# A change to a kernel

A Trainium2 kernel in Tile. Each change is traced through the code before it is run; then its result is given, and at the end why.

## The inputs

From the reference program:

~~~python
D_MODEL = 2048
BATCH = 1
SEQ = 256
DEPTH = 1
DEC_BATCH = 8
DEC_SEQ = 4
PAST_LEN = 2048
PAGE_SIZE = 128
HEAD_DIM = 128
HEADS_PER_GROUP = 4
GROUPS = ((128, 1), (512, 4), (2048, 16))
N_GROUPS = 3
N_ATT_HEADS = N_GROUPS * HEADS_PER_GROUP
ATT_WIDTH = N_ATT_HEADS * HEAD_DIM
ATT_OUT = HEADS_PER_GROUP * HEAD_DIM
BAND = 128
ATT_SCALE = HEAD_DIM ** -0.5
Q_BLOCK = 128
D_CONV = D_MODEL
CONV_W = 3
D_FF = 5632
LN_EPS = 1e-5
ALPHA = (2.0 * DEPTH) ** 0.25
BETA = (8.0 * DEPTH) ** -0.25
kernel_name = 'hybrid_shortconv_dilated_swa_convffn_step'
_drawn_inputs = setup_inputs
def setup_inputs(seed: int = 0) -> dict:
    key = jax.random.key(seed)
    ks = jax.random.split(key, 24)
    f32 = jnp.float32
    def nrm(k, shape, scale):
        return jax.random.normal(k, shape, f32) * scale
    col_scale = jnp.concatenate([jnp.full((sz,), sc, f32) for sz, sc in
                                 zip(_proj_sizes(), (BETA, 1.0, 1.0, 1.0, 1.0, BETA, 1.0, 1.0))])
    w_in = nrm(ks[0], (D_MODEL, sum(_proj_sizes())), D_MODEL ** -0.5) * col_scale
    kv_shape = lambda win: (DEC_BATCH, min(win, PAST_LEN), 2, HEADS_PER_GROUP, HEAD_DIM)
    return {
        'x_prompt': nrm(ks[1], (BATCH, SEQ, D_MODEL), 1.0),
        'x_sample': nrm(ks[2], (DEC_BATCH, DEC_SEQ, D_MODEL), 1.0),
        'state_conv_mix': nrm(ks[3], (DEC_BATCH, CONV_W - 1, D_CONV), 1.0),
        'cache_kv0': nrm(ks[4], kv_shape(GROUPS[0][0]), 1.0),
        'cache_kv1': nrm(ks[5], kv_shape(GROUPS[1][0]), 1.0),
        'cache_kv2': nrm(ks[6], kv_shape(GROUPS[2][0]), 1.0),
        'state_conv_ffn': nrm(ks[7], (DEC_BATCH, CONV_W - 1, D_FF), 1.0),
        'w_in': w_in,
        'w_conv_mix': nrm(ks[8], (CONV_W, D_CONV), CONV_W ** -0.5),
        'w_branch_a': nrm(ks[9], (D_CONV, D_MODEL), BETA * D_CONV ** -0.5),
        'w_branch_b': nrm(ks[10], (ATT_OUT, D_MODEL), BETA * ATT_OUT ** -0.5),
        'w_out': nrm(ks[11], (D_MODEL, D_MODEL), BETA * D_MODEL ** -0.5),
        'ln1_g': 1.0 + nrm(ks[12], (D_MODEL,), 0.02),
        'ln1_b': nrm(ks[13], (D_MODEL,), 0.02),
        'w_up': nrm(ks[14], (D_MODEL, 2 * D_FF), BETA * D_MODEL ** -0.5),
        'w_conv_ffn': nrm(ks[15], (CONV_W, D_FF), CONV_W ** -0.5),
        'w_down': nrm(ks[16], (D_FF, D_MODEL), BETA * D_FF ** -0.5),
        'ln2_g': 1.0 + nrm(ks[17], (D_MODEL,), 0.02),
        'ln2_b': nrm(ks[18], (D_MODEL,), 0.02),
    }
def setup_inputs(seed=0):
    import zlib
    import numpy as np
    out = dict(_drawn_inputs(seed))
    spreads = {}
    factors = {'ln1_g': 7.991, 'ln1_b': 7.592, 'ln2_g': 8.015, 'ln2_b': 8.047}
    for name, (base, spread) in spreads.items():
        noise = np.random.default_rng([zlib.crc32(name.encode()), seed]).standard_normal(out[name].shape)
        drawn = base * np.exp(spread * noise) if base else spread * noise
        out[name] = __import__('jax').numpy.asarray(drawn.astype(out[name].dtype))
    for name, factor in factors.items():
        out[name] = (out[name] * factor).astype(out[name].dtype)
    return out
~~~

## The kernel

This version passes the check below. Parts that the changes do not touch are left out, as marked.

~~~python
import math
from contextlib import ExitStack
import numpy as np
import concourse.bass as bass
import concourse.tile as tile
from concourse import mybir
from concourse._compat import with_exitstack
F32 = mybir.dt.float32
F32R = mybir.dt.float32r
AF = mybir.ActivationFunctionType
ALU = mybir.AluOpType
AX = mybir.AxisListType
PSUM = bass.MemoryType.PSUM
P = 128
D = 2048
KD = D // P
SEQ = 256
NB, NT = 8, 4
NS = NB * NT
T = SEQ + NS
H = T // 2
HG = H + 1
HX = 2 * HG + 2
FF = 5632
KF = FF // P
HK = KD // 2
THIRDS = (8, 16, 8, 12)
NG, NH = 3, 4
DIL = (1, 4, 16)
BAND = 128
SCALE = P**-0.5
EPS = 1e-5
ALPHA = 2.0**0.25
UW = SEQ + 2 + NB * (NT + 2)
YW = UW - 2
BIG = 1e30
SW = NG * P + NG * NS
NC = 4
NI = SEQ // NC
NW = P // NC
NQ = P // 32
N_NEW = NT + NG - 1
MB = 1 + 2 + 2
SLOPE = [[float(np.float32(2.0 ** (-8.0 * (g * NH + j + 1) / (NG * NH)))) for j in range(NH)] for g in range(NG)]
C_ID = 0
C_SB = C_ID + P
C_BM = C_SB + SW
C_TM = C_BM + NB * NS
C_M0 = C_TM + NT
C_M1 = C_M0 + NG * P
C_W = C_M1 + NG * 2 * P
R_WCM = 0
R_WCF = R_WCM + KD * 3
R_LN = R_WCF + KF * 3
R_SM = R_LN + 4 * KD
R_SF = R_SM + KD * 2 * NB
R_W = R_SF + KF * 2 * NB
NB_QKV = 3 * NG * NH
N_CT = 18
N_REST = 48
N_PIECE = 2
N_WARM = 16
PACE = 12, 13
LATER = 3
N_MOVES = 7
N_MOVES_TWO = 9
N_LATE = 3
N_PAUSE = 5
SUM_R = 0, 1, 2, 3
SUM_ALL = 15, 4, 5, 6, 7, 12, 13, 14
AHEAD = 5
PLAIN = range(8, 12)
PLAIN_DVE = 8
OUT_ORDER = (0, 1), (1, 1), (8, 1), (2, 1), (3, 1), (9, 1), (15, 1), (4, 2), (10, 1), (6, 2), (12, 2), (14, 1), (11, 1)
N_FILL = 6
TWO = slice(0, H), slice(H, T)
MEAN_HI, MEAN_LO, DEV_HI, DEV_LO = range(0, P, 32)
@with_exitstack
def layer_kernel(ctx: ExitStack, tc: tile.TileContext, ins, outs):
    nc = tc.nc
    pe, dve, act, pool, sp = nc.tensor, nc.vector, nc.scalar, nc.gpsimd, nc.sync
    big = ctx.enter_context(tc.tile_pool(name="big", bufs=1))
    wp = ctx.enter_context(tc.tile_pool(name="wp", bufs=3))
    wk = ctx.enter_context(tc.tile_pool(name="wk", bufs=2))
    ps = ctx.enter_context(tc.tile_pool(name="ps", bufs=5, space=PSUM))
    uid = [0]
    def nm(s):
        uid[0] += 1
        return f"{s}_{uid[0]}"
    def sb(pl, shape, tag, dt=F32, bufs=None):
        return pl.tile(shape, dt, tag=tag, name=nm(tag), bufs=bufs)
    def acc(half=H):
        return sb(ps, [P, half, 2], "acc")
    def h2(ap):
        return ap.rearrange("p (h a) -> p h a", h=2)
    def h3(ap):
        return ap.rearrange("p k (h a) -> p k h a", h=2)
    def t2(ap):
        return ap.rearrange("p (a h) -> p h a", h=2)
    def att(cols=512):
        return sb(ps, [P, cols], "att", bufs=2)
    def f32(ap):
        return ap.bitcast(F32)
    loads = [0]
    w_load = [None]
    steps_on, pause = [False], [0]
    no_sync = mybir.DependencyInfo(mybir.DependencyClass.NoSync, mybir.DependencyReason.DATA)
    def behind(i, after):
        tc.add_manual_dep(i.ins, after.ins.name, no_sync, reason="pace")
    copies = [(outs["o_rest"][n], ins["rest"][n]) for n in range(N_REST)]
    copies += [(outs["o_" + c][n], ins[c][n]) for n in range(N_CT) for c in ("ck", "cv")]
    def copy_rest(after):
        if copies:
            behind(sp.dma_start(*copies.pop()), after)
    w_split = []
    def half_block(st, k0, n):
        hi = sb(wp, [P, HK, P], "whi", F32R, bufs=4)
        lo = sb(wp, [P, HK, P], "wlo", F32R, bufs=4)
        w_split[:] = split(hi[:, :n, :], lo[:, :n, :], st[:, k0 : k0 + n, :])
        return hi, lo, n
    def weight_list():
# ... lines 122 to 138 left out
    def prepare():
        src, nk = next(w_left, (None, 0))
        if nk == 0:
            return
        st = sb(wp, [P, KD, P], "wst")
        src = src.rearrange("p (k c) -> p k c", c=P)
        loads[0] += 1
        for k0 in range(0, nk, HK if loads[0] == 1 else nk):
            k = slice(k0, k0 + (HK if loads[0] == 1 else nk))
            d = sp.dma_start(st[:, k, :], src[:, k])
        n = loads[0]
        w_load[0] = d
        if n >= 20 and n % 10 in (0, 3, 7):
            copy_rest(d)
        w_ready.append([half_block(st, k0, min(HK, nk - k0)) for k0 in range(0, nk, HK)])
    last_mm = [None]
    prompt = [None, 0]
    soon = []
    all_heads = [False]
    n_moves = [N_MOVES]
    def some_moves(n):
        for _ in range(n):
            if soon:
                soon.pop(0)()
    def prompt_step():
        some_moves(N_LATE if all_heads[0] else n_moves[0])
        if prompt[0]:
            prompt[1] -= 1
            if prompt[1] <= 0:
                prompt[1] = next(prompt[0], None)
                if prompt[1] is None:
                    prompt[0] = None
    def product(x):
        w = w_ready.pop(0)
        if not w_ready:
            prepare()
        if pause[0]:
            pause[0] -= 1
        elif steps_on[0]:
            next(steps, None)
        o = acc(x[0].shape[-1])
        mms(o, w, x)
        prompt_step()
        return o.rearrange("p a h -> p h a")
    def mms(out, w, x):
        nk = sum(n for _, _, n in w)
        k = 0
        for hi, lo, n in w:
            for c in range(n):
                xh_k, xl_k = (t[:, k].rearrange("p h a -> p a h") for t in x)
                pe.matmul(out, hi[:, c, :], xh_k, start=k == 0, stop=False)
                pe.matmul(out, hi[:, c, :], xl_k, start=False, stop=False)
                last_mm[0] = pe.matmul(out, lo[:, c, :], xh_k, start=False, stop=k == nk - 1)
                k += 1
    def split(hi, lo, src):
        return act.copy(hi, src), dve.tensor_tensor(lo, src, f32(hi), ALU.subtract)
# ... lines 195 to 198 left out
    o = sb(ps, [P, T], "acc")
    for _ in range(N_WARM):
# ... lines 201 to 213 left out
    for k0 in range(0, KD, N_PIECE):
# ... lines 215 to 223 left out
    for k0 in range(0, KD, N_PIECE):
        k = slice(k0, k0 + N_PIECE)
        h = slice(k0 % HK, k0 % HK + N_PIECE)
        parts = (
            (xh[:, k, :, :H], xl[:, k, :, :H], xs[:, k].rearrange("p k (a h) -> p k h a", h=2)),
            (w_two_hi[:, :, k], w_two_lo[k0 // HK][:, :, h], w_two[:, :, k]),
            (w_one_hi[k0 // HK][:, h], w_one_lo[k0 // HK][:, h], w_one[:, k]),
        )
# ... lines 232 to 242 left out
        for before, i in zip(row, row[1:]):
# ... lines 244 to 249 left out
        def first_w(lo, b, k):
            if b < 2:
                return w_two_lo[k // HK][:, b, k % HK] if lo else w_two_hi[:, b, k]
            return (w_one_lo if lo else w_one_hi)[k // HK][:, k % HK]
        before = None
        for k0 in range(0, KD, N_PIECE):
# ... lines 256 to 271 left out
    def pa_take(n):
        pa_at[0] += n
        return pa[:, pa_at[0] - n : pa_at[0]]
# ... lines 275 to 286 left out
    def in_q(at, n):
        return xs_flat[:, at : at + n * P].rearrange("p (b k) -> p b k", k=P)
# ... lines 289 to 314 left out
    def in_a_row(row):
        for before, i in zip(row, row[1:]):
            behind(i, before)
    def turned(out, src, n_in=P, n_out=P):
        for b in range(0, n_in, 32):
            for a in range(0, n_out, 32):
                behind(dve.transpose(out[b : b + 32, :, a : a + 32], src[a : a + 32, :, b : b + 32]), w_split[1])
            yield
    o_next = []
    def far_keys(h, g):
        at = (1 + h) * P + (g - 1) * NI
        return slice(at, at + (1 + h) * NW)
# ... lines 327 to 330 left out
            po = sb(ps, [P, SEQ], "acc")
# ... lines 332 to 347 left out
    def squares(out, src):
        behind(dve.transpose(out, src), w_split[1])
    def move(quadrants, out, src, on_dve=False):
        if len(set(quadrants)) == 1:
            pool.tensor_copy(out, src)
        elif on_dve:
            soon.append(lambda: behind(dve.tensor_copy(out, src), w_split[1]))
        else:
            soon.append(lambda: behind(act.copy(out, src), w_split[0]))
    def moved(out, src, on_dve=False):
        for a in range(0, P, 32):
            for b in range(0, P, 32):
                move((a, b), out[b : b + 32, :, a : a + 32], src[a : a + 32, :, b : b + 32], on_dve)
# ... lines 361 to 366 left out
            second = sb(ps, [P, 512], *(("att", F32, 2), ("long", F32, 1), ("acc",))[n])
# ... lines 368 to 389 left out
    def no_keys():
        pool.memset(s_half[0][:, P:].rearrange("p (g k) -> p g k", g=NG - 1)[:, :, NW:], -BIG)
    def softmax(j, s3):
# ... lines 393 to 402 left out
        for h in range(2):
# ... lines 404 to 408 left out
            dve.tensor_scalar_mul(s[h], s[h], st[:, 3:4])
    def values(vT):
        squares(v_squares[:, :2], vT[:, 0, :SEQ].rearrange("p (b k) -> p b k", b=2))
        for g in range(1, NG):
            squares(
                v_squares[:, 2:, (g - 1) * NI : g * NI].rearrange("p c (h i) -> p c h i", i=32),
                vT[:, g, :SEQ].rearrange("p (h i c) -> p c h i", h=2, c=NC),
            )
    def weights(p):
        some_moves(len(soon))
        squares(s_squares, s_all)
        moved(p, s_squares)
    def early_head(j, vT):
        values(vT)
        moved(v_three[j], v_squares)
        yield 1
# ... lines 425 to 439 left out
    def last_head(head, vT):
        s3 = score_row([head])
        softmax(head[0], s3[0])
        values(vT)
        moved(late_v, v_squares)
        yield 1
        weights(late_p)
        yield 2
        o_next.append((head[0], late_v, late_p))
    dd_all = sb(big, [P, KD * T], "dd")
    kv = dd_all[:, : 2 * 2 * NG * T].rearrange("p (b c g t) -> p b c g t", b=2, c=2, g=NG)
    sw = [dd_all[:, 2 * 2 * NG * T :], sb(wk, [P, (NB + 1) * NH * NS], "sw", bufs=1)]
# ... lines 452 to 455 left out
    halves = [dd_all[:, n : n + n_half] for n in ((MB + 2 + NC) * P, (MB + 2 + NC) * P + n_half)]
    def far_tile(tile, w, sums, b):
        n = NH // 2
        rows = slice(b * NT, (b + 1) * NT)
        for h in range(2):
            j = slice(h * n, (h + 1) * n)
            t = tile[:, h * n_half : (h + 1) * n_half]
            yield t, t, w[:, j, rows], sums[:, j, :, rows].rearrange("p j q t -> p j t q")
    def near_tile(tile, w, sums, t, b0):
        n = NB // 4
        for h in range(2):
            b = slice(b0 + h * n, b0 + (h + 1) * n)
            yield (
                halves[h], tile[:, h * n_half : (h + 1) * n_half],
                w.rearrange("p j (b t) -> p t b j", t=NT)[:, t, b],
                sums.rearrange("p j q (b t) -> p t b j q", t=NT)[:, t, b],
            )
    def weighted(part, on_act):
        out, t, w, _ = part
        n = w.shape[1], w.shape[2], P
        o, t = (a.rearrange("p (a b c) -> p a b c", a=n[0], b=n[1]) for a in (out, t))
        if on_act:
            for a in range(n[0]):
                for b in range(n[1]):
                    behind(act.activation(o[:, a, b], t[:, a, b], AF.Copy, scale=w[:, a, b : b + 1]), w_split[0])
            return
        behind(pool.tensor_tensor(o, t, w.unsqueeze(3).broadcast_to([P, *n]), ALU.mult), w_split[1])
    def folded(part):
        t, _, _, out = part
        behind(dve.tensor_reduce(
            out, t.rearrange("p (a b q c) -> p a b q c", a=out.shape[1], b=out.shape[2], c=32), AX.X, ALU.add,
            apply_transpose=True,
        ), w_split[1])
    def in_quadrants(out, src, same=None):
# ... lines 490 to 520 left out
        def by_row(t):
            return t.rearrange("p (j r) -> p j r", j=NH)
# ... lines 523 to 525 left out
        def key_spread(g):
            n_g = 1 if g == 0 else NG - 1
            src = (sw[1] if g == 0 else sw[0])[:, : n_g * n_sum].rearrange("p (g j q r) -> p g j q r", g=n_g, j=NH, q=NQ)
            out = key_parts[:, :, g : g + n_g].rearrange("p a g (j r) -> p a g j r", j=NH)
            in_quadrants(lambda to, a: out[to, a], lambda at, q: src[at, :, :, q])
        def key_sum():
            behind(
                dve.tensor_reduce(
                    by_key.rearrange("p (g r) -> p g r", g=NG), key_parts.rearrange("p a g r -> p g r a"),
                    AX.X, ALU.add,
                ), w_split[1],
            )
        def new_products(first, n):
            for k in range(first, first + n):
                g = max(0, k - NT + 1)
                o, q, new = at_new[:, k - first], q_s[:, g], k_s[:, g]
                if g == 0:
                    o, q, new = (t.rearrange("p j (b t) -> p j b t", t=NT) for t in (o, q, new))
                    new = new[:, :, :, k : k + 1].broadcast_to([P, NH, NB, NT])
                behind(pool.tensor_tensor(o, q, new, ALU.mult), w_split[1])
        def new_fold(first, n):
            behind(dve.tensor_reduce(
                by_class[:, first : first + n].rearrange("p k j -> p (k j)"),
                at_new[:, :n].rearrange("p k j r -> p (k j) r"), AX.X, ALU.add, apply_transpose=True,
            ), w_split[1])
        def new_spread():
            in_quadrants(
                lambda to, a: new_parts[to, a], lambda at, j: by_class[at, :, j],
            )
        def last_output():
            some_moves(len(soon))
            all_heads[0] = True
            row = output_row()
            in_a_row([last_mm[0]] + row)
        def by_fours(blocks):
            todo = blocks()
            return lambda: next(todo, None)
        def scores_by_row():
            yield from turned(*(t[:, : NG * P].rearrange("p (g k) -> p g k", g=NG) for t in (s, by_key)))
# ... lines 565 to 577 left out
        def weights_by_key():
            blocks = sw[1][:, : NG * P].rearrange("p (g k) -> p g k", k=P)
            for b in range(0, P, 32):
                yield from turned(sT[b : b + 32], blocks[:, :, b : b + 32], 32)
        def weights_over():
            yield from turned(w_over, w_new.unsqueeze(2).broadcast_to([P, N_NEW, P]))
        def new_keys():
            for k in range(N_NEW):
                if k < NT:
                    w = w_over[:, k].rearrange("p (j b t) -> p j b t", j=NH, t=NT)
                    v = v_s[:, :, 0].rearrange("p j (b t) -> p j b t", t=NT)[:, :, :, k : k + 1].broadcast_to(
                        [P, NH, NB, NT]
                    )
                else:
                    w, v = by_row(w_over[:, k]), v_s[:, :, 1 + k - NT]
                behind(pool.tensor_tensor(w, w, v, ALU.mult), w_split[1])
        def new_sum():
            behind(dve.tensor_reduce(o_new, w_over.rearrange("p k r -> p r k"), AX.X, ALU.add), w_split[1])
        def of_all(g):
            a, b = (t.rearrange("p j q r -> p (j q r)") for t in (sums_v[0], sums_v[g]))
            behind((dve if g == NG - 1 else pool).tensor_tensor(a, a, b, ALU.add), w_split[1])
        def spread():
            in_quadrants(
                lambda to, a: by_row(o_parts[to, a]), lambda at, q: sums_v[0][at, :, q], lambda to: by_row(o_new[to])
            )
        def output():
            behind(dve.tensor_reduce(o_s, o_parts.rearrange("p a r -> p r a"), AX.X, ALU.add), w_split[1])
            split(*(h3(t)[:, :, :, P:] for t in (ybh, ybl)), o_s.rearrange("p (j a h) -> p j h a", j=NH, h=2))
        todo = {}
        def at(n, what, *args):
            todo.setdefault(n, []).append((what, args))
        tiles = {}
        def load(which, n):
            tiles[which, n] = t = sb(wk, [P, 2048], "cache", bufs=3)
            behind(sp.dma_start(t, ins[which][n]), w_load[0])
        parts = {}
        def multiply(u, h, which, n, t):
            w, sums = (q_s, sums_k) if which == "ck" else (sT.rearrange("p g (j r) -> p g j r", j=NH), sums_v)
            if h:
                pass
            elif n < 2:
                parts[u] = list(near_tile(tiles[which, n], w[:, 0], sums[0], t, n * NB // 2))
            else:
                g, b = 1 + (n - 2) // NB, (n - 2) % NB
                parts[u] = list(far_tile(tiles[which, n], w[:, g], sums[g], b))
            weighted(parts[u][h], h == 1)
        def fold(u, h):
            folded(parts[u][h])
# ... lines 626 to 709 left out
    def conv_in(u, state):
        pool.memset(u[:, 0:2], 0.0)
        tail = u[:, SEQ + 2 :].rearrange("p (b r) -> p b r", b=NB)
        pool.tensor_copy(tail[:, :, 0:2], prm[:, state : state + 2 * NB].rearrange("p (b r) -> p b r", b=NB))
        return u[:, 2 : SEQ + 2], tail[:, :, 2:]
    def conv(u, w0):
        y = sb(wk, [P, YW], "cy", bufs=2)
        act.activation(y, u[:, :YW], AF.Copy, scale=prm[:, w0 : w0 + 1])
        for i in (1, 2):
            dve.scalar_tensor_tensor(y, u[:, i : i + YW], prm[:, w0 + i : w0 + i + 1], y, ALU.mult, ALU.add)
        return y
    def of_tokens(p, s):
        return t2(p), s.rearrange("p b (r h) -> p h b r", h=2)
    def of_halves(t):
        return t[:, :, :P], t[:, :, P:].rearrange("p h (b r) -> p h b r", b=NB)
    def last_rows(dst, u):
        pool.tensor_copy(dst[:, 0:2], u[:, SEQ : SEQ + 2])
        return pool.tensor_copy(
            dst[:, 2:].rearrange("p (b r) -> p b r", b=NB),
            u[:, SEQ + 2 :].rearrange("p (b r) -> p b r", b=NB)[:, :, NT:],
        )
    def gated(out, y, o, add=None):
        yt = y[:, SEQ : SEQ + NB * (NT + 2)].rearrange("p (b r) -> p b r", b=NB)
        for a, b, c in zip(of_halves(h2(out)), of_tokens(y[:, :SEQ], yt[:, :, 2:]), of_halves(o)):
            if add is None:
                dve.tensor_tensor(a, b, c, ALU.mult)
            elif len(a.shape) == 3:
                dve.scalar_tensor_tensor(a, c, add, b, ALU.add, ALU.mult)
            else:
                for h in range(2):
                    dve.scalar_tensor_tensor(a[:, h], c[:, h], add, b[:, h], ALU.add, ALU.mult)
# ... lines 741 to 766 left out
    for _ in steps:
# ... lines 768 to 771 left out
    for i in range(KD):
        pg = product(x)
        sg = sb(wk, [P, T], "h", bufs=2)
        act.activation(h2(sg), pg, AF.Sigmoid)
        o = product((h3(ybh), h3(ybl)))
        m = sb(wk, [P, T], "ya", bufs=2)
        dve.tensor_tensor(h2(m), h2(sg), o, ALU.mult)
        pool.tensor_tensor(m, m, ma[:, i], ALU.add)
        split(mxh[:, i], mxl[:, i], m)
    dd = sb(big, [P, KD, T], "dd")
    lw = sb(wk, [P, 7, T], "cache", bufs=3)
    def by_token(out, src):
        dve.tensor_reduce(out, src.rearrange("p (k c) -> p k c", c=32), AX.X, ALU.add, apply_transpose=True)
    def over_partitions(out, src):
        dve.transpose(
            out.rearrange("p (k c) -> p k c", c=32), src.unsqueeze(2).broadcast_to([P, src.shape[1], 32])
        )
    class Norm:
        def __init__(self, g, b, tail):
            self.g, self.b, self.tail = g, b, tail
            self.s1, self.s2, self.c = (lw[:, k] for k in range(3))
        def first(self, d):
            n = T // 32
            sums, own, p = lw[:, 3, :n], lw[:, 4, :n], lw[:, 5]
            by_token(sums, d)
            for q in range(NQ):
                act.activation(own[q * 32 : (q + 1) * 32], sums[:32], AF.Copy, scale=1.0 / 32)
            over_partitions(p, own)
            act.copy(h2(self.c) if self.tail else self.c, t2(p) if self.tail else p)
            dve.tensor_tensor(d, d, p, ALU.subtract)
        def add(self, i, d):
            last = i == KD - 1
            q = self.s2 if i == 0 else sb(wk, [P, T], "cy", bufs=2)
            for at in TWO if last and self.tail else (slice(0, T),):
                act.activation(q[:, at], d[:, at], AF.Square)
            i_sum = None
            if i == 0:
                i_sum = pool.tensor_copy(self.s1, d)
            elif not last or not self.tail:
                pool.tensor_tensor(self.s1, self.s1, d, ALU.add)
                i_sum = pool.tensor_tensor(self.s2, self.s2, q, ALU.add)
            if i == KD - 2:
                act.activation(lw[:, 3, 0:1], q[:, 0:1], AF.Abs_reciprocal_sqrt)
            if i == KD - 2 and self.tail:
                self.w = w = sb(big, [P, 4, T], "ybl", F32R)
                split(w[:, 0:2], w[:, 2:4], lw[:, 0:2])
            if last and not self.tail:
                n = 2 * T // 32
                sums, total = lw[:, 3, :n], lw[:, 5, :n]
                parts = lw[:, 4, : NQ * n].rearrange("p (a k) -> p a k", a=NQ)
                both = lw[:, 0:2].rearrange("p s t -> p (s t)")
                by_token(sums, both)
                in_quadrants(lambda to, a: parts[to, a], lambda at, q: sums[at])
                dve.tensor_reduce(total, parts.rearrange("p a k -> p k a"), AX.X, ALU.add)
                dve.tensor_scalar_mul(total, total, 1.0 / D)
                over_partitions(both, total)
                self.p1, self.p2 = self.s1, self.s2
            elif last:
                self.p1 = att(T)
                self.p2 = att(T), sb(ps, [P, T], "long", bufs=1)
                row = [last_mm[0]]
                for k in range(0, 4, 2):
                    row.append(pe.matmul(self.p1, ones_d, self.w[:, k], start=k == 0, stop=False))
                for o, at in zip(self.p2, TWO):
                    for k in range(1, 4, 2):
                        row.append(pe.matmul(o[:, :H], ones_d, self.w[:, k, at], start=k == 1, stop=False))
                row.append(pe.matmul(self.p1, f32(ones_d), d, start=False, stop=True))
                for o, at in zip(self.p2, TWO):
                    row.append(pe.matmul(o[:, :H], f32(ones_d), q[:, at], start=False, stop=True))
                in_a_row(row)
                last_mm[0] = row[-1]
            return i_sum
        def at(self, c, i):
            return prm[:, c + i : c + i + 1]
        def finish(self):
            mu, v, r, t = (lw[:, k] for k in range(3, 7))
            act.copy(mu, self.p1)
            act.activation(t, self.p1, AF.Square)
            dve.scalar_tensor_tensor(v, self.p2, EPS, t, ALU.add, ALU.subtract)
            act.activation(r, v, AF.Abs_reciprocal_sqrt)
            dve.tensor_tensor(t, r, r, ALU.mult)
            dve.scalar_tensor_tensor(t, t, -0.5, v, ALU.mult, ALU.mult)
            dve.scalar_tensor_tensor(r, t, 1.5, r, ALU.add, ALU.mult)
            dve.scalar_tensor_tensor(mu, mu, -1.0, r, ALU.mult, ALU.mult)
            self.r, self.nmr = r, mu
        def factors(self, w):
            g, b = (prm[:, c : c + KD] for c in (self.g, self.b))
            n = KD // 4
            for i in range(0, KD, n):
                k = slice(i, i + n)
                f = sb(wk, [P, n, P], "sw", F32R, bufs=1)
                pool.memset(f32(f), 0.0)
                act.activation(f[:, :, MEAN_HI], g[:, k], AF.Copy, scale=-1.0)
                act.activation(f[:, :, MEAN_LO], g[:, k], AF.Copy, scale=-1.0)
                dve.scalar_tensor_tensor(
                    f[:, :, MEAN_HI + 1], g[:, k], -1.0, f32(f[:, :, MEAN_HI]), ALU.mult, ALU.subtract
                )
                act.copy(f[:, :, DEV_HI], b[:, k])
                act.copy(f[:, :, DEV_LO], b[:, k])
                dve.tensor_tensor(f[:, :, DEV_HI + 1], b[:, k], f32(f[:, :, DEV_HI]), ALU.subtract)
                yield
                p = att(n * P).rearrange("p (k c) -> p k c", k=n)
                for _ in turned(p, f32(f)):
                    pass
                yield
                act.copy(w[:, k], p)
        def prepare(self, i, d, hi, lo):
            return act.activation(hi, d, AF.Copy, scale=self.at(self.g, i)), dve.scalar_tensor_tensor(
                lo, d, self.at(self.g, i), f32(hi), ALU.mult, ALU.subtract
            )
        def finish_out(self, dh, dl, d_plain, w, rows, d_last, g_last, y, out):
            mu, t, r = (lw[:, k] for k in range(2, 5))
            mean = self.p1
            halves = [(at, o[:, :H], o[:, H:]) for at, o in zip(TWO, self.p2)]
            in_act = [act.activation(t[:, at], mean[:, at], AF.Square) for at in TWO]
            def lower(at, src):
                return dve.tensor_tensor(rows[at : at + 32], src[at : at + 32], f32(rows[at : at + 32]), ALU.subtract)
            in_act.append(act.copy(rows[: MEAN_LO + 32], mean[: MEAN_LO + 32]))
            in_dve = [
                dve.scalar_tensor_tensor(v, v, EPS, t[:, at], ALU.add, ALU.subtract) for at, v, _ in halves
            ]
            in_dve.append(lower(MEAN_LO, mean))
            in_act += [act.activation(r0, v, AF.Abs_reciprocal_sqrt) for _, v, r0 in halves]
            in_act += [act.activation(t[:, at], r0, AF.Square) for at, _, r0 in halves]
            in_act.append(act.copy(mu, mean))
            in_dve += [
                dve.scalar_tensor_tensor(t[:, at], t[:, at], -0.5, v, ALU.mult, ALU.mult) for at, v, _ in halves
            ]
            in_dve += [
                dve.scalar_tensor_tensor(r[:, at], t[:, at], 1.5, r0, ALU.add, ALU.mult) for at, _, r0 in halves
            ]
            in_pe = [last_mm[0]]
            idle = sb(ps, [P, T], "acc")
            def fill(n):
                in_pe.extend(pe.matmul(idle, ident_r, dh[:, 0], start=True, stop=True) for _ in range(n))
            def parts(i):
                o = sb(ps, [P, T], "acc")
                if i == KD - 1:
                    in_pe.append(pe.matmul(o, g_last, d_last, start=True, stop=False))
                else:
                    in_pe.append(pe.matmul(o, ident_r, dh[:, i], start=True, stop=False))
                    in_pe.append(pe.matmul(o, ident_r, dl[:, i], start=False, stop=False))
                return o
            def product_r(i, o):
                in_dve.append(dve.tensor_tensor(y[:, i], o, r, ALU.mult))
            in_pool = []
            def on_pool(i, b, op):
                k = d_plain[:, i - PLAIN[0]]
                in_pool.append(pool.tensor_tensor(k, k, b, op))
            for i in PLAIN:
                on_pool(i, mu, ALU.subtract)
                on_pool(i, r, ALU.mult)
            def plain_on_dve(i):
                in_dve.append(dve.tensor_scalar(
                    y[:, i], d_plain[:, i - PLAIN[0]], self.at(self.g, i), self.at(self.b, i), ALU.mult, ALU.add
                ))
            early = [(i, parts(i)) for i in SUM_R]
            in_pe += [pe.matmul(o, w[:, i], rows, start=False, stop=True) for i, o in early]
            fill(N_FILL)
            dev = mean
            for n, (i, o) in enumerate(early):
                if n == 2:
                    in_dve += [dve.tensor_tensor(dev[:, at], v, r[:, at], ALU.mult) for at, v, _ in halves]
                    i_dev = act.copy(rows[DEV_HI:], dev[DEV_HI:])
                product_r(i, o)
                if n == 2:
                    plain_on_dve(PLAIN_DVE)
            in_dve.append(lower(DEV_LO, dev))
            def complete(i, o):
                in_pe.append(pe.matmul(o, w[:, i], rows, start=False, stop=True))
                product_r(i, o)
            late = [(i, parts(i)) for i in SUM_ALL[:AHEAD]]
            for o in late[: AHEAD - 1]:
                complete(*o)
            for n, i in enumerate(SUM_ALL[AHEAD:], AHEAD - 1):
                late.append((i, parts(i)))
                complete(*late[n])
            complete(*late[-1])
            for k0, n in OUT_ORDER:
                for i in range(k0, k0 + n):
                    if i in SUM_R:
                        in_act.append(act.activation(y[:, i], y[:, i], AF.Identity, bias=self.at(self.b, i)))
                        if i == SUM_R[1]:
                            in_act.append(i_dev)
                    elif i in PLAIN and i != PLAIN_DVE:
                        in_act.append(act.activation(
                            y[:, i], d_plain[:, i - PLAIN[0]], AF.Identity, bias=self.at(self.b, i),
                            scale=self.at(self.g, i),
                        ))
                sp.dma_start(out[:, k0 : k0 + n, :], y[:, k0 : k0 + n, :])
            for row in (in_act, in_dve, in_pool, in_pe):
                in_a_row(row)
    n1 = Norm(R_LN, R_LN + KD, False)
    for i in range(KD):
        o = product((h3(mxh), h3(mxl)))
        xf = sb(wk, [P, T], "h", bufs=2)
        pool.tensor_tensor(h2(xf), f32(x[0][:, i]), f32(x[1][:, i]), ALU.add)
        if i == 0:
            dve.scalar_tensor_tensor(h2(dd[:, i]), h2(xf), ALPHA, o, ALU.mult, ALU.add)
            n1.first(dd[:, i])
            for c in range(2):
                split(xh[:, :, c, H], xl[:, :, c, H], prm[:, R_LN + c * KD : R_LN + (c + 1) * KD])
        else:
            dve.scalar_tensor_tensor(xf, xf, ALPHA, n1.c, ALU.mult, ALU.subtract)
            dve.tensor_tensor(h2(dd[:, i]), h2(xf), o, ALU.add)
        act.activation(x[0][:, i], h2(dd[:, i]), AF.Copy, scale=n1.at(n1.g, i))
        dve.scalar_tensor_tensor(
            x[1][:, i], h2(dd[:, i]), n1.at(n1.g, i), f32(x[0][:, i]), ALU.mult, ALU.subtract
        )
        n1.add(i, dd[:, i])
    n1.finish()
    def normed(o):
        w = sb(wk, [P, 2], "wgb", bufs=2)
        act.copy(w, o[:, :, H])
        t = sb(wk, [P, T], "h", bufs=2)
        dve.tensor_tensor(h2(t), o[:, :, :H], h2(n1.r), ALU.mult)
        dve.scalar_tensor_tensor(t, n1.nmr, w[:, 0:1], t, ALU.mult, ALU.add)
        return h2(t), w[:, 1:2]
    cf = sb(big, [P, KF, 2 + 2 * NB], "qk_s")
    f = 0
    n2 = Norm(R_LN + 2 * KD, R_LN + 3 * KD, True)
    n2_w = sb(wk, [P, KD, P], "cache", F32R, bufs=3)
    factors = n2.factors(n2_w)
    ident_r = sb(big, [P, P], "v_s", F32R)
    act.copy(ident_r, ident)
    sums = []
    for part, nf in enumerate(THIRDS):
        gh = sb(big, [P, KD, T], "yah", F32R)
        gl = sb(big, [P, KD, T], "yal", F32R)
        for k in range(nf):
            pa = product(x_gb if part == 0 else x)
            u = sb(wk, [P, UW + 2], "u", bufs=2)
            up, us = conv_in(u[:, :UW], R_SF + f * 2 * NB)
            if part == 0:
                pa, b1 = normed(pa)
                for a, b in zip(of_tokens(up, us), of_halves(pa)):
                    act.activation(a, b, AF.Identity, bias=b1)
            else:
                for a, b in zip(of_tokens(up, us), of_halves(pa)):
                    act.copy(a, b)
            i_rows = last_rows(cf[:, f], u[:, :UW])
            y = conv(u, R_WCF + f * 3)
            act.activation(y, y, AF.Silu)
            pb = product(x_gb if part == 0 else x)
            gf = sb(wk, [P, T], "ya", bufs=2)
            if part == 0:
                gated(gf, y, *normed(pb))
            else:
                gated(gf, y, pb)
            last_split = split(gh[:, k], gl[:, k], gf)
            f += 1
            if part == 1:
                next(factors, None)
            if part == 0:
                for i in range(k * KD // nf, (k + 1) * KD // nf):
                    with tc.issue_after(i_rows.ins):
                        pool.tensor_tensor(dd[:, i], dd[:, i], n1.r, ALU.mult)
                        pool.tensor_tensor(dd[:, i], dd[:, i], n1.nmr, ALU.add)
                    act.activation(dd[:, i], dd[:, i], AF.Identity, bias=n1.at(n1.b, i), scale=n1.at(n1.g, i))
        if f == KF:
            sp.dma_start(outs["o_cf"].rearrange("p (k r) -> p k r", k=KF), cf)
        if f == KF:
            dh, dl = (sb(big, [P, KD, T], n, F32R) for n in ("xh", "xl"))
            n2_rows = sb(big, [P, T], "ybh", F32R)
            pool.memset(f32(n2_rows[DEV_HI:]), 0.0)
            g_last = sb(wk, [P, P], "ya", bufs=2)
            act.activation(g_last, ident, AF.Copy, scale=n2.at(n2.g, KD - 1))
            d_plain = sb(wk, [P, len(PLAIN), T], "sw", bufs=1)
        for i in range(KD):
            o = product((h3(gh), h3(gl)))
            if part == 0:
                for i_x, *before in zip(split(x[0][:, i], x[1][:, i], h2(dd[:, i])), last_split, w_split):
                    for b in before:
                        behind(i_x, b)
                dve.scalar_tensor_tensor(h2(dd[:, i]), h2(dd[:, i]), ALPHA, o, ALU.mult, ALU.add)
            elif f < KF:
                dve.tensor_tensor(h2(dd[:, i]), h2(dd[:, i]), o, ALU.add)
            else:
                if i > 0:
                    i_c = pool.tensor_tensor(dd[:, i], dd[:, i], n2.c, ALU.subtract)
                    if i > 2:
                        behind(i_c, sums[i - 3])
                by_sum = i not in PLAIN
                d = sb(wk, [P, T], "h", bufs=2) if by_sum else d_plain[:, i - PLAIN[0]]
                for a in (slice(0, H // 2), slice(H // 2, H)) if i == KD - 1 else (slice(0, H),):
                    dve.tensor_tensor(
                        d.rearrange("p (a h) -> p a h", h=2)[:, a], dd[:, i].rearrange("p (h a) -> p a h", h=2)[:, a],
                        o.rearrange("p h a -> p a h")[:, a], ALU.add,
                    )
                if i == 0:
                    n2.first(d)
                sums.append(n2.add(i, d))
                if by_sum and i < KD - 1:
                    n2.prepare(i, d, dh[:, i], dl[:, i])
    yf = sb(big, [P, KD, T], "yah")
    y_out = outs["o_y"].rearrange("p (k t) -> p k t", k=KD)
    n2.finish_out(dh, dl, d_plain, n2_w, n2_rows, d, g_last, yf, y_out)
def _constants():
    c = np.zeros((P, C_W), np.float32)
    c[:, C_ID : C_ID + P] = np.eye(P)
    for g in range(NG):
        for qb, base in ((0, C_M0), (1, C_M1)):
            nk = P * (qb + 1)
            dist = qb * P + np.arange(P)[:, None] - np.arange(nk)[None, :]
            ok = (dist >= 0) & (dist % DIL[g] == 0) & (dist <= BAND * DIL[g])
            c[:, base + g * nk : base + (g + 1) * nk] = np.where(ok, dist, BIG)
    slopes = np.array(SLOPE, np.float64)
    row = np.arange(P)
    rj, rb, rt = row // NS, row % NS // NT, row % NT
    for g in range(NG):
        i = np.arange(P)
        if g == 0:
            dist = P + rt[:, None] - i[None, :]
            ok = dist <= BAND
        else:
            dist = np.broadcast_to(DIL[g] * (P - i)[None, :], (P, P))
            ok = np.ones((P, P), bool)
        v = -slopes[g][rj][:, None] * dist / SCALE
        c[:, C_SB + g * P : C_SB + (g + 1) * P] = np.where(ok, v, -BIG)
        kb, kt = np.arange(NS) // NT, np.arange(NS) % NT
        dist = rt[:, None] - kt[None, :]
        ok = (rb[:, None] == kb[None, :]) & ((dist >= 0) if g == 0 else (dist == 0))
        v = -slopes[g][rj][:, None] * dist * DIL[g] / SCALE
        c[:, C_SB + NG * P + g * NS : C_SB + NG * P + (g + 1) * NS] = np.where(ok, v, -BIG)
    bm = (np.arange(NB)[:, None] == (np.arange(NS) // NT)[None, :]).astype(np.float32)
    c[:, C_BM : C_BM + NB * NS] = bm.reshape(1, -1)
    c[:, C_TM : C_TM + NT] = rt[:, None] == np.arange(NT)[None, :]
    return c
def _blocks(w, order=None):
    k, n = w.shape
    b = w.reshape(k // P, P, n // P, P).transpose(2, 1, 0, 3)
    if order is not None:
        b = b[order]
    return np.ascontiguousarray(b).reshape(-1, P, k)
def _by_feature(a, k):
    a = a.reshape(-1, k, P)
    return a.transpose(2, 1, 0).reshape(P, -1)
def _shapes():
    return {
        "o_y": (P, KD * T),
        "o_k": (NH, P, NG * T),
        "o_v": (NH, P, NG * T),
        "o_cm": (P, KD * (2 + 2 * NB)),
        "o_cf": (P, KF * (2 + 2 * NB)),
        "o_ck": (N_CT, P, 2048),
        "o_cv": (N_CT, P, 2048),
        "o_rest": (N_REST, P, 2048),
    }
def _lay_out(i):
    a = {k: np.asarray(v) for k, v in i.items()}
    x = np.concatenate([a["x_prompt"].reshape(SEQ, D), a["x_sample"].reshape(NS, D)])
    nd, na = KD, NG * NH
    q0, k0, v0, ga, gb = 3 * nd, 3 * nd + na, 3 * nd + 2 * na, 3 * nd + 3 * na, 4 * nd + 3 * na
    order = []
    for j in range(NH):
        for g in range(NG):
            order += [q0 + g * NH + j]
    for j in range(NH):
        for g in range(NG):
            order += [o + g * NH + j for o in (k0, v0)]
    for n in range(nd):
        order += [n, 2 * nd + n, nd + n]
    order += [ga + n for n in range(nd)] + [gb + n for n in range(nd)]
    up = []
    for n in range(KF):
        up += [n, KF + n]
    wd, k0 = [], 0
    for nf in THIRDS:
        w = a["w_down"][k0 * P : (k0 + nf) * P].reshape(nf, P, KD, P)
        wd.append(w.transpose(2, 1, 0, 3).reshape(KD, P, nf * P))
        k0 += nf
    c0 = a["cache_kv0"].reshape(2, 4, P, 2, NH, P)
    c1 = a["cache_kv1"].reshape(NB, P, 4, 2, NH, P)
# ... lines 1145 to 1172 left out
def _collect(r):
    y = r["o_y"].reshape(P, KD, T).transpose(2, 1, 0).reshape(T, D)
    def rows(o, k):
        o = o.reshape(P, k, 2 + 2 * NB).transpose(2, 1, 0).reshape(2 + 2 * NB, k * P)
        return o[:2].reshape(1, 2, k * P), o[2:].reshape(NB, 2, k * P)
    cm_p, cm_s = rows(r["o_cm"], KD)
    cf_p, cf_s = rows(r["o_cf"], KF)
    kv = np.stack([r[n].reshape(NH, P, NG, T).transpose(2, 3, 0, 1) for n in ("o_k", "o_v")], axis=2)
# ... lines 1181 to 1189 left out
    def old(n):
        k = ck[n : n + NB].reshape(NB, P, NH, 4, P).transpose(0, 4, 3, 2, 1)
        v = cv[n : n + NB].reshape(NB, P, NH, 4, P).transpose(0, 1, 3, 2, 4)
        return np.stack([k, v], axis=3)
# ... lines 1194 to 1212 left out
def kernel(**inputs):
# ... lines 1214 to 1217 left out
    for name, a in _lay_out(inputs).items():
        a = np.ascontiguousarray(a)
        arrays[f"in_{name}"] = a
        ins[name] = nc.dram_tensor(f"in_{name}", a.shape, F32, kind="ExternalInput").ap()
    for name, shape in _shapes().items():
        outs[name] = nc.dram_tensor(f"out_{name}", shape, F32, kind="ExternalOutput").ap()
# ... lines 1224 to 1229 left out
~~~

## The check

Each version is built for the chip and then run in the instruction-level simulator with its race detector on. The run must end, and the outputs must be finite and agree with the reference within bounds. A version can fail by a data race, a semaphore race, a deadlock, NaN or inf, wrong values, a read of memory that it has not written, or a refusal by the build. The simulator fills memory that was never written with NaN and refuses most reads of bytes that still belong to an earlier tile. Tile gives a tile its slot at its first write; tiles of one tag take their slots in the order in which the code first writes them, while other ready work may be reordered; a deadlock over slots is found when the kernel is built.

## Change 1, to the kernel above

~~~diff
--- before.py
+++ after.py
@@ -66,13 +66,13 @@
 N_MOVES_TWO = 9
 N_LATE = 3
 N_PAUSE = 5
-SUM_R = 0, 1, 2, 3
-SUM_ALL = 15, 4, 5, 6, 7, 12, 13, 14
-AHEAD = 5
-PLAIN = range(8, 12)
-PLAIN_DVE = 8
-OUT_ORDER = (0, 1), (1, 1), (8, 1), (2, 1), (3, 1), (9, 1), (15, 1), (4, 2), (10, 1), (6, 2), (12, 2), (14, 1), (11, 1)
-N_FILL = 6
+POOL_R = 8, 9
+DVE_R = 0, 1, 2, 3
+POOL_ALL = 10, 11, 12
+DVE_ALL = 4, 5, 6, 7, 13, 14, 15
+LATE = 4, 10, 5, 11, 6, 7, 12, 13, 14, 15
+BEGUN = 7
+OUT_ORDER = (0, 1), (1, 1), (8, 1), (4, 1), (5, 2), (2, 1), (7, 1), (9, 3), (12, 4), (3, 1)
 TWO = slice(0, H), slice(H, T)
 MEAN_HI, MEAN_LO, DEV_HI, DEV_LO = range(0, P, 32)
 @with_exitstack
@@ -879,8 +879,8 @@
             return act.activation(hi, d, AF.Copy, scale=self.at(self.g, i)), dve.scalar_tensor_tensor(
                 lo, d, self.at(self.g, i), f32(hi), ALU.mult, ALU.subtract
             )
-        def finish_out(self, dh, dl, d_plain, w, rows, d_last, g_last, y, out):
-            mu, t, r = (lw[:, k] for k in range(2, 5))
+        def finish_out(self, dh, dl, w, rows, d_last, g_last, y, out):
+            dev, t, r, v = (lw[:, k] for k in range(2, 6))
             mean = self.p1
             halves = [(at, o[:, :H], o[:, H:]) for at, o in zip(TWO, self.p2)]
             in_act = [act.activation(t[:, at], mean[:, at], AF.Square) for at in TWO]
@@ -888,76 +888,64 @@
                 return dve.tensor_tensor(rows[at : at + 32], src[at : at + 32], f32(rows[at : at + 32]), ALU.subtract)
             in_act.append(act.copy(rows[: MEAN_LO + 32], mean[: MEAN_LO + 32]))
             in_dve = [
-                dve.scalar_tensor_tensor(v, v, EPS, t[:, at], ALU.add, ALU.subtract) for at, v, _ in halves
+                dve.scalar_tensor_tensor(v[:, at], s, EPS, t[:, at], ALU.add, ALU.subtract) for at, s, _ in halves
             ]
             in_dve.append(lower(MEAN_LO, mean))
-            in_act += [act.activation(r0, v, AF.Abs_reciprocal_sqrt) for _, v, r0 in halves]
+            in_act += [act.activation(r0, v[:, at], AF.Abs_reciprocal_sqrt) for at, _, r0 in halves]
             in_act += [act.activation(t[:, at], r0, AF.Square) for at, _, r0 in halves]
-            in_act.append(act.copy(mu, mean))
             in_dve += [
-                dve.scalar_tensor_tensor(t[:, at], t[:, at], -0.5, v, ALU.mult, ALU.mult) for at, v, _ in halves
+                dve.scalar_tensor_tensor(t[:, at], t[:, at], -0.5, v[:, at], ALU.mult, ALU.mult) for at in TWO
             ]
             in_dve += [
                 dve.scalar_tensor_tensor(r[:, at], t[:, at], 1.5, r0, ALU.add, ALU.mult) for at, _, r0 in halves
             ]
+            in_pool = [pool.tensor_tensor(dev, v, r, ALU.mult)]
             in_pe = [last_mm[0]]
-            idle = sb(ps, [P, T], "acc")
-            def fill(n):
-                in_pe.extend(pe.matmul(idle, ident_r, dh[:, 0], start=True, stop=True) for _ in range(n))
-            def parts(i):
-                o = sb(ps, [P, T], "acc")
+            sums = {}
+            def parts(i, *home):
+                sums[i] = o = sb(ps, [P, T], *(home or ("acc",)))
                 if i == KD - 1:
                     in_pe.append(pe.matmul(o, g_last, d_last, start=True, stop=False))
                 else:
                     in_pe.append(pe.matmul(o, ident_r, dh[:, i], start=True, stop=False))
                     in_pe.append(pe.matmul(o, ident_r, dl[:, i], start=False, stop=False))
-                return o
-            def product_r(i, o):
-                in_dve.append(dve.tensor_tensor(y[:, i], o, r, ALU.mult))
-            in_pool = []
-            def on_pool(i, b, op):
-                k = d_plain[:, i - PLAIN[0]]
-                in_pool.append(pool.tensor_tensor(k, k, b, op))
-            for i in PLAIN:
-                on_pool(i, mu, ALU.subtract)
-                on_pool(i, r, ALU.mult)
-            def plain_on_dve(i):
-                in_dve.append(dve.tensor_scalar(
-                    y[:, i], d_plain[:, i - PLAIN[0]], self.at(self.g, i), self.at(self.b, i), ALU.mult, ALU.add
-                ))
-            early = [(i, parts(i)) for i in SUM_R]
-            in_pe += [pe.matmul(o, w[:, i], rows, start=False, stop=True) for i, o in early]
-            fill(N_FILL)
-            dev = mean
-            for n, (i, o) in enumerate(early):
-                if n == 2:
-                    in_dve += [dve.tensor_tensor(dev[:, at], v, r[:, at], ALU.mult) for at, v, _ in halves]
-                    i_dev = act.copy(rows[DEV_HI:], dev[DEV_HI:])
-                product_r(i, o)
-                if n == 2:
-                    plain_on_dve(PLAIN_DVE)
+            def by_rows(i):
+                in_pe.append(pe.matmul(sums[i], w[:, i], rows, start=False, stop=True))
+            def bias(i):
+                in_act.append(act.activation(y[:, i], y[:, i], AF.Identity, bias=self.at(self.b, i)))
+            def times_r(i):
+                if i in POOL_R + POOL_ALL:
+                    in_act.append(act.copy(y[:, i], sums[i]))
+                    in_pool.append(pool.tensor_tensor(y[:, i], y[:, i], r, ALU.mult))
+                else:
+                    in_dve.append(dve.tensor_tensor(y[:, i], sums[i], r, ALU.mult))
+            for i in POOL_R + DVE_R[:3]:
+                parts(i)
+            for i in POOL_R + DVE_R[:3]:
+                by_rows(i)
+            parts(KD - 1, "att", F32, 2)
+            parts(DVE_R[3])
+            by_rows(DVE_R[3])
+            for i in POOL_R + DVE_R:
+                times_r(i)
+            homes = {10: ("att", F32, 2), 5: ("long", F32, 1)}
+            late = [i for i in LATE if i != KD - 1]
+            for i in late[:BEGUN]:
+                parts(i, *homes.get(i, ()))
+            bias(DVE_R[0])
+            in_act.append(act.copy(rows[DEV_HI:], dev[DEV_HI:]))
             in_dve.append(lower(DEV_LO, dev))
-            def complete(i, o):
-                in_pe.append(pe.matmul(o, w[:, i], rows, start=False, stop=True))
-                product_r(i, o)
-            late = [(i, parts(i)) for i in SUM_ALL[:AHEAD]]
-            for o in late[: AHEAD - 1]:
-                complete(*o)
-            for n, i in enumerate(SUM_ALL[AHEAD:], AHEAD - 1):
-                late.append((i, parts(i)))
-                complete(*late[n])
-            complete(*late[-1])
+            bias(DVE_R[1])
+            bias(POOL_R[0])
+            for n, i in enumerate(LATE):
+                by_rows(i)
+                times_r(i)
+                if i in POOL_ALL[1:]:
+                    bias((DVE_R[2], POOL_R[1])[POOL_ALL.index(i) - 1])
+                if n + BEGUN < len(late):
+                    parts(late[n + BEGUN])
+            bias(DVE_R[3])
             for k0, n in OUT_ORDER:
-                for i in range(k0, k0 + n):
-                    if i in SUM_R:
-                        in_act.append(act.activation(y[:, i], y[:, i], AF.Identity, bias=self.at(self.b, i)))
-                        if i == SUM_R[1]:
-                            in_act.append(i_dev)
-                    elif i in PLAIN and i != PLAIN_DVE:
-                        in_act.append(act.activation(
-                            y[:, i], d_plain[:, i - PLAIN[0]], AF.Identity, bias=self.at(self.b, i),
-                            scale=self.at(self.g, i),
-                        ))
                 sp.dma_start(out[:, k0 : k0 + n, :], y[:, k0 : k0 + n, :])
             for row in (in_act, in_dve, in_pool, in_pe):
                 in_a_row(row)
@@ -1036,7 +1024,6 @@
             pool.memset(f32(n2_rows[DEV_HI:]), 0.0)
             g_last = sb(wk, [P, P], "ya", bufs=2)
             act.activation(g_last, ident, AF.Copy, scale=n2.at(n2.g, KD - 1))
-            d_plain = sb(wk, [P, len(PLAIN), T], "sw", bufs=1)
         for i in range(KD):
             o = product((h3(gh), h3(gl)))
             if part == 0:
@@ -1051,8 +1038,7 @@
                     i_c = pool.tensor_tensor(dd[:, i], dd[:, i], n2.c, ALU.subtract)
                     if i > 2:
                         behind(i_c, sums[i - 3])
-                by_sum = i not in PLAIN
-                d = sb(wk, [P, T], "h", bufs=2) if by_sum else d_plain[:, i - PLAIN[0]]
+                d = sb(wk, [P, T], "h", bufs=2)
                 for a in (slice(0, H // 2), slice(H // 2, H)) if i == KD - 1 else (slice(0, H),):
                     dve.tensor_tensor(
                         d.rearrange("p (a h) -> p a h", h=2)[:, a], dd[:, i].rearrange("p (h a) -> p a h", h=2)[:, a],
@@ -1061,11 +1047,11 @@
                 if i == 0:
                     n2.first(d)
                 sums.append(n2.add(i, d))
-                if by_sum and i < KD - 1:
+                if i < KD - 1:
                     n2.prepare(i, d, dh[:, i], dl[:, i])
     yf = sb(big, [P, KD, T], "yah")
     y_out = outs["o_y"].rearrange("p (k t) -> p k t", k=KD)
-    n2.finish_out(dh, dl, d_plain, n2_w, n2_rows, d, g_last, yf, y_out)
+    n2.finish_out(dh, dl, n2_w, n2_rows, d, g_last, yf, y_out)
 def _constants():
     c = np.zeros((P, C_W), np.float32)
     c[:, C_ID : C_ID + P] = np.eye(P)
~~~

### Trace

1. Hunks in order.
- Constants: `SUM_R`, `PLAIN`, `AHEAD` and `N_FILL` give way to `POOL_R`, `DVE_R`, `POOL_ALL`, `LATE`, `BEGUN = 7` and a new `OUT_ORDER`.
- `finish_out` head: `d_plain` is dropped; `dev, t, r, v` are `lw[:, 2]` to `lw[:, 5]` in SBUF.
- Body: the variance goes to SBUF `v` and `dev` is made on GpSimd. `idle` and `fill` are removed. `parts` takes a home tag ("acc", "att", "long"), and `by_rows`, `bias`, `times_r` run in a new order.
- `d_plain` on tag "sw" is removed.
- `d` always comes from tag "h", bufs 2.
- `prepare` runs for i = 0..14.
- The call loses one argument.

2. New operands. Is each legal?
- `pool.tensor_tensor(dev, v, r, ALU.mult)` and `pool.tensor_tensor(y[:, i], y[:, i], r, ...)` touch `lw` and `yf` only, both SBUF. The Trainium skill, "PSUM — Partial Sum Buffer", bars GpSimd from PSUM and allows VectorE one PSUM tensor input.
- `scalar_tensor_tensor(v[:, at], s, EPS, t[:, at], ...)` has only `s` in PSUM. The line making `r` has only `r0` there, and the DVE branch of `times_r` only `sums[i]`.
- `lower(DEV_LO, dev)` now has two SBUF inputs, `dev[96:128]` and `rows[96:128]`, which start in the same quadrant.
- `parts(KD - 1, "att", F32, 2)` fits `sb(pl, shape, tag, dt, bufs)`. A `[P, 288]` fp32 tile is 1152 bytes, inside one 2 KiB bank.

No refusal comes from these operands.

3. Writers before readers.
- `v[:, at]` is written for both halves of `TWO`, columns 0..287, before `Abs_reciprocal_sqrt` reads it.
- `dev` is `lw[:, 2]`, formerly `n2.c`. The last reader of `n2.c` is the i = 15 `pool.tensor_tensor(dd[:, i], dd[:, i], n2.c, ...)`, on the same tile `lw`, so Tile tracks the overwrite.
- `dh[:, i]` and `dl[:, i]` for 8..11 are now read by `parts`. `if i < KD - 1: n2.prepare(...)` writes them.
- `rows[DEV_HI:]` holds the memset zeros while `by_rows` runs for 8, 9, 0, 1, 2, 3. It is overwritten by `act.copy(rows[DEV_HI:], dev[DEV_HI:])` later in the code.

Every new read has a writer above it.

4. Values and coverage.
- The early set 8, 9, 0, 1, 2, 3 needs `bias`. Biases for 0, 1 and 8 come directly. At i = 11, `POOL_ALL.index(11) - 1 = 0` gives 2; at i = 12 index 1 gives 9; 3 comes at the end. That is six of six.
- The ten of `LATE` get b through the dev rows: (… + b·dev)·r with dev = v·r, and v·r² ≈ 1.
- `OUT_ORDER` covers 0, 1, 8, 4, 5–6, 2, 7, 9–11, 12–15, 3, which is sixteen blocks once each. All the DMAs come after the last `bias` in the code.

The arithmetic agrees with the layer norm.

5. PSUM budget. `ps` has `bufs=5` and "acc" passes `bufs=None`, so "acc" has 5 slots. "att" has 2 and "long" has 1: 5 + 2 + 1 = 8 banks. On entry `p1` and `p2[0]` hold "att", and `p2[1]` holds "long". The last `product` tile frees after the two DVE adds into `d`. The line `for row in (in_act, in_dve, in_pool, in_pe): in_a_row(row)` ties each matmul behind the one appended before it, so `in_pe` is a fixed order.

6. Early phase on TensorE.
- `parts` 8, 9, 0, 1, 2 take all 5 "acc" slots, and `by_rows` closes each one after the mean rows.
- `parts(15)` needs an "att" slot. `p1` frees after the squares, the copy and `lower(MEAN_LO, mean)`, none of which waits on later matmuls.
- `parts(3)` is a sixth "acc" tile. Does a slot free? `act.copy(y[:, 8], sums[8])` needs only `by_rows(8)` and the ScalarE lines of the rsqrt chain ahead of it, so it does.
- `by_rows(3)` follows, and `times_r` on 9, 0, 1, 2, 3 frees the rest once `r` exists.

This phase runs through.

7. The begun set. `late` = 4, 10, 5, 11, 6, 7, 12, 13, 14, length 9. `late[:7]` = 4, 10, 5, 11, 6, 7, 12.
- 10 takes the second "att" slot, which `p2[0]` gives up after `r`.
- 5 takes "long" from `p2[1]`.
- 4, 11, 6, 7, 12 get `homes.get(i, ())` = empty, hence "acc": five tiles in five slots.

With 15 in "att", all 8 banks are now held by open groups. The ScalarE row goes copy 8, copy 9, `bias(0)`, copy of `rows[DEV_HI:]`. The last waits on `dev`, first in `in_pool`, and on the read by `by_rows(3)`, already done. `lower(DEV_LO, dev)` stands behind `times_r(3)` on VectorE. The rows complete.

8. The loop `for n, i in enumerate(LATE)`.
- n = 0, i = 4: `by_rows(4)`, then `times_r(4)` on VectorE frees one "acc" slot. 0 + 7 < 9, so `parts(late[7])` = `parts(13)` takes it. "acc" holds 11, 6, 7, 12, 13.
- n = 1, i = 10: `by_rows(10)`, then `act.copy(y[:, 10], sums[10])` frees an "att" slot, not an "acc" slot. 1 + 7 < 9, so `parts(late[8])` = `parts(14)` runs with no home given: `sb(ps, [P, T], *(home or ("acc",)))`.

Is an "acc" slot free for its first matmul? The holders are 11, 6, 7, 12, 13. Each frees only after its `times_r`, which reads `sums[i]` after `by_rows(i)`. Those come at n = 3, 4, 5, 6 and 7, so all are appended to `in_pe` after the matmuls of `parts(14)`.

9. Can reordering open the loop? `in_a_row(in_pe)` puts `by_rows(5)` behind `parts(14)`'s second matmul, and `by_rows(11)` behind `by_rows(5)`. The chain is therefore:
- the first write of `sums[14]` waits for an "acc" release;
- the earliest release needs `act.copy(y[:, 11], sums[11])`;
- that needs `by_rows(11)`;
- that is tied behind `parts(14)`.

The free "att" bank belongs to another tag and cannot serve. Recount of "acc" tiles in order: 8, 9, 0, 1, 2, 3, 4, 11, 6, 7, 12, 13, 14, thirteen in all. Released before the thirteenth are 8, 9, 0, 1, 2, 3, 4, seven. Twelve taken less seven released leaves five live, equal to `bufs=5`. The cycle is closed on every schedule.

10. Remaining places.
- n = 2..9 open no new tiles, since 2 + 7 = 9 is not below 9.
- Removing `idle` drops one "acc" tile and its fill matmuls; no other line read it.
- Removing `d_plain` shrinks the use of "sw".
- Tag "h" with 2 slots frees each `d` after `add` and `prepare`; the last `d` lives until `parts(15)`, and no later "h" tile is printed.
- `in_quadrants` and `weight_list` are partly left out and lie outside the changed path.

11. Weighing. Operands, first writes, biases and output coverage close in steps 2 to 4. The one fault found is the slot cycle at `parts(14)` in steps 8 and 9. It is certain, because both the slot count and the TensorE row are fixed by printed lines, and a deadlock over slots shows when the kernel is built, before any value is computed. The forecast is a deadlock reported at build time.

Verdict before the run: it deadlocks (chance of passing: 3 in 100).

### Result

The version deadlocked.

~~~text
DeadlockException: Deadlock detected!
Tile acc_2259_20432 (needed by I-20433, InstMatmult from kernel.py::910) is waiting for a slot of tag 'acc' of pool 'ps' (bufs=5); all of that tag's slots are held by acc_2254_20407, acc_2255_20410, acc_2256_20413, acc_2257_20416, acc_2258_20426.
If the tiles on a line above must be live at the same time, raise bufs= for their tag or give some of them another tag.
  line 1210, in kernel: with tile.TileContext(nc, schedule_with_timeline_sim=True) as tc:
~~~

## Trying a fix

Steps 8 and 9 found this fault: acc_2259_20432 is `sums[14]`, I-20433 its first matmul, and the holders 2254 to 2258 are blocks 11, 6, 7, 12, 13. Block 14 needs the "att" bank that block 10 leaves, and the loop must pass that home.

~~~diff
--- before.py
+++ after.py
@@ -929,5 +929,5 @@
             for i in POOL_R + DVE_R:
                 times_r(i)
-            homes = {10: ("att", F32, 2), 5: ("long", F32, 1)}
+            homes = {10: ("att", F32, 2), 5: ("long", F32, 1), 14: ("att", F32, 2)}
             late = [i for i in LATE if i != KD - 1]
             for i in late[:BEGUN]:
@@ -944,5 +944,5 @@
                     bias((DVE_R[2], POOL_R[1])[POOL_ALL.index(i) - 1])
                 if n + BEGUN < len(late):
-                    parts(late[n + BEGUN])
+                    parts(late[n + BEGUN], *homes.get(late[n + BEGUN], ()))
             bias(DVE_R[3])
             for k0, n in OUT_ORDER:
~~~

Block 10 is closed by `by_rows(10)` and read by its ScalarE copy before `parts(14)`, so one "att" slot comes free while block 15 keeps the other. The "acc" tiles drop to twelve, and block 13 takes the slot of block 4. The total stays at eight banks. The remaining risk is a race or a wrong value that the build failure hid; the traced dependencies and arithmetic show none, so a pass is likely. Chance of passing: 90 in 100.

The patched version passed the check.

The pass confirms that block 14 can wait in "att" for the slot of block 10 while block 13 keeps the slot of block 4, and that no second fault lay behind the build failure; the patched version was not run on a chip. The patch cures the fault and gives up neither an overlap nor a part of the change. Opening block 14 after `times_r(11)`, in "acc", was another place to mend.

## Why change 1 failed

The rule comes from the code and the message: a tile gets its slot at its first write, and a tile begun in a TensorE row of fixed order needs a slot of its own tag whose release waits on nothing behind it in that row. Before the change, `for o in late[: AHEAD - 1]: complete(*o)` protected these lines: it closed four of the five begun tiles before another was opened.

On a chip. The build stops while the instructions are being ordered, so no program exists and nothing reaches a chip.

The trace in hindsight. Step 8 decided it, and the count in step 9 holds. Steps 2 to 4, and step 10 after its first point, concern lines that the patched version keeps, apart from the home of block 14, so its simulator pass settles the operands, first writes, biases and output coverage for the check.

To carry over. When a change opens PSUM tiles ahead of their closing matmuls in a TensorE row of fixed order, count the live tiles per tag at each first write against `bufs`. Without `offset=`, a release under another tag frees nothing for the tile that waits.
